# A change to a kernel

A Trainium2 kernel in Tile for eight cores. Each change is traced through the code before it is run; then its result is given, and at the end why.

## The inputs

From the reference program:

~~~python
D_MODEL = 2048
BATCH = 1
SEQ = 256
DEPTH = 1
DEC_BATCH = 1
DEC_SEQ = 256
PAST_LEN = 128
D_MIX = D_MODEL
W_RG = D_MIX // 2
RG_BLOCKS = 4
RG_BS = W_RG // RG_BLOCKS
RG_C = 8.0
CONV_W = 4
CONV_LEFT = 2
GLA_HEADS = 4
GLA_DV = (D_MIX - W_RG) // GLA_HEADS
GLA_DK = GLA_DV // 2
GK_RANK = 16
GATE_NORM = 16.0
CHUNK = 64
D_FF = 4 * D_MODEL
EPS = 1e-6
QK_W = GLA_HEADS * GLA_DK
V_W = GLA_HEADS * GLA_DV
P_IN = 2 * W_RG + 2 * QK_W + 2 * V_W + 2 * GK_RANK
kernel_name = 'hymba_style_rglru_gla_encoder'
_drawn_inputs = setup_float32
def setup_float32(seed: int = 0) -> dict:
    key = jax.random.key(0)
    ks = jax.random.split(key, 32)
    f32 = jnp.float32
    def nrm(k, shape, scale):
        return scale * jax.random.normal(k, shape, f32)
    def gain(k, n):
        return 1.0 + 0.05 * jax.random.normal(k, (DEPTH, n), f32)
    def lam(k):
        u = jax.random.uniform(k, (DEPTH, W_RG), f32, 0.9, 0.999)
        sg = u ** (1.0 / RG_C)
        return jnp.log(sg) - jnp.log1p(-sg)
    return {
        'x_prompt': jax.random.normal(ks[0], (BATCH, SEQ, D_MODEL), f32),
        'x_sample': jax.random.normal(ks[1], (DEC_BATCH, DEC_SEQ, D_MODEL), f32),
        'norm_mix_pre': gain(ks[2], D_MODEL),
        'w_in': nrm(ks[3], (DEPTH, D_MODEL, P_IN), D_MODEL ** -0.5),
        'rg_conv_w': nrm(ks[4], (DEPTH, CONV_W, W_RG), CONV_W ** -0.5),
        'rg_conv_b': nrm(ks[5], (DEPTH, W_RG), 0.02),
        'rg_a_w_fwd': nrm(ks[6], (DEPTH, RG_BLOCKS, RG_BS, RG_BS), RG_BS ** -0.5),
        'rg_a_b_fwd': nrm(ks[7], (DEPTH, W_RG), 0.02),
        'rg_i_w_fwd': nrm(ks[8], (DEPTH, RG_BLOCKS, RG_BS, RG_BS), RG_BS ** -0.5),
        'rg_i_b_fwd': nrm(ks[9], (DEPTH, W_RG), 0.02),
        'rg_lambda_fwd': lam(ks[10]),
        'rg_a_w_bwd': nrm(ks[11], (DEPTH, RG_BLOCKS, RG_BS, RG_BS), RG_BS ** -0.5),
        'rg_a_b_bwd': nrm(ks[12], (DEPTH, W_RG), 0.02),
        'rg_i_w_bwd': nrm(ks[13], (DEPTH, RG_BLOCKS, RG_BS, RG_BS), RG_BS ** -0.5),
        'rg_i_b_bwd': nrm(ks[14], (DEPTH, W_RG), 0.02),
        'rg_lambda_bwd': lam(ks[15]),
        'gla_gk_w_fwd': nrm(ks[16], (DEPTH, GK_RANK, QK_W), GK_RANK ** -0.5),
        'gla_gk_b_fwd': nrm(ks[17], (DEPTH, QK_W), 0.1),
        'gla_gk_w_bwd': nrm(ks[18], (DEPTH, GK_RANK, QK_W), GK_RANK ** -0.5),
        'gla_gk_b_bwd': nrm(ks[19], (DEPTH, QK_W), 0.1),
        'gla_norm': gain(ks[20], GLA_DV),
        'w_out': nrm(ks[21], (DEPTH, D_MIX, D_MODEL), D_MIX ** -0.5),
        'norm_mix_post': gain(ks[22], D_MODEL),
        'norm_ffn_pre': gain(ks[23], D_MODEL),
        'w_up': nrm(ks[24], (DEPTH, D_MODEL, D_FF), D_MODEL ** -0.5),
        'w_down': nrm(ks[25], (DEPTH, D_FF, D_MODEL), D_FF ** -0.5),
        'norm_ffn_post': gain(ks[26], D_MODEL),
    }
def setup_float32(seed=0):
    import zlib
    import numpy as np
    out = dict(_drawn_inputs(seed))
    spreads = {}
    factors = {'rg_a_b_fwd': 40.523,
     'rg_i_b_fwd': 23.885,
     'rg_a_b_bwd': 42.371,
     'rg_i_b_bwd': 21.993,
     'gla_gk_b_fwd': 3.536,
     'gla_gk_b_bwd': 3.623}
    for name, (base, spread) in spreads.items():
        noise = np.random.default_rng([zlib.crc32(name.encode()), seed]).standard_normal(out[name].shape)
        drawn = base * np.exp(spread * noise) if base else spread * noise
        out[name] = __import__('jax').numpy.asarray(drawn.astype(out[name].dtype))
    for name, factor in factors.items():
        out[name] = (out[name] * factor).astype(out[name].dtype)
    return out
def setup_inputs():
    return {k: jnp.asarray(v).astype(jnp.bfloat16) for k, v in setup_float32(0).items()}
~~~

## The kernel

This version passes the check below.

~~~python
import ml_dtypes
import numpy as np
import concourse.bass as bass
from concourse import mybir
F32 = mybir.dt.float32
BF = mybir.dt.bfloat16
ACT = mybir.ActivationFunctionType
OP = mybir.AluOpType
G8 = [list(range(8))]
D = 2048
EPS = 1e-6
NB = ("core_a", "core_b")
ALL = ("core_a", "core_b", "hbm")
def input_shard_spec():
    s = {
        "rg_conv_w": (None, None, NB),
        "rg_conv_b": (None, NB),
        "gla_gk_w_fwd": (None, None, NB),
        "gla_gk_w_bwd": (None, None, NB),
        "gla_gk_b_fwd": (None, NB),
        "gla_gk_b_bwd": (None, NB),
        "w_up": (None, None, ALL),
        "w_down": (None, ALL, None),
    }
    for d in ("fwd", "bwd"):
        s["rg_a_w_" + d] = (None, NB, None, None)
        s["rg_i_w_" + d] = (None, NB, None, None)
        s["rg_a_b_" + d] = (None, NB)
        s["rg_i_b_" + d] = (None, NB)
        s["rg_lambda_" + d] = (None, NB)
    return s
def _consts():
    ident = np.eye(128, dtype=np.float32)
    z = np.zeros((128, 136), np.float32)
    za = np.zeros((128, 132), np.float32)
    for p in range(128):
        r, t = p // 16, p % 16
        z[p, t * 8 + 7] = 1
        za[p, (r % 2) * 64 + t * 4 + 3] = 1
    mx = np.ones((128, 128), np.float32)
    my = np.zeros((128, 64), np.float32)
    for j in range(128):
        for i in range(128):
            if j // 64 == i // 64:
                mx[j, i] = 1.0 if i >= j else 0.0
        for i in range(64):
            my[j, i] = 1.0 if i <= j % 64 else 0.0
    i = np.arange(128)
    bs4 = (i[:, None] // 4 == i[None, :] // 4).astype(np.float32)
    bs8 = (i[:, None] // 8 == i[None, :] // 8).astype(np.float32)
    return np.concatenate([ident, mx, my, z, za, bs4, bs8], 1).astype(ml_dtypes.bfloat16)
def kernel(tc, ins, outs):
    nc = tc.nc
    V, S, P, T, Q = nc.vector, nc.scalar, nc.gpsimd, nc.tensor, nc.sync
    pid = nc.partition_id()
    n256 = (pid // 2) * 256
    n128 = (pid // 2) * 128
    s_id = pid & 1
    xs = [ins["x_prompt"], ins["x_sample"]]
    cm_d = nc.inline_tensor(_consts(), name="c_cm")
    ET = mybir.EngineType
    with tc.sbuf_pool(name="sb", bufs=1) as pool, tc.sbuf_pool(name="wk", bufs=2) as wk, \
            tc.psum_pool(name="pm", bufs=5) as pm, tc.psum_pool(name="pt", bufs=2) as pt, \
            tc.psum_pool(name="ps", bufs=1) as ps, \
            tc.manual_schedule(engines={ET.PE, ET.Activation, ET.DVE, ET.Pool, ET.SP}):
        def sb(shape, dt, name, tag=None):
            return pool.tile(shape, dt, name=name, tag=tag or name)
        def mm_tile():
            return pm.tile([128, 512], F32, name="mm")
        prm_r = [sb([12, 128], BF, "prm_r%d" % i) for i in range(2)]
        r0 = 0
        prm_ops = []
        def prow_load(ap, n):
            nonlocal r0
            prm_ops.append((r0, n, ap))
            r0 += n
            return r0 - n
        def rows(nm):
            return ins[nm][0].rearrange("(m c) -> m c", c=128)
        i_cw = prow_load(ins["rg_conv_w"][0].rearrange("j (m c) -> (j m) c", c=128), 8)
        i_cb = prow_load(rows("rg_conv_b"), 2)
        i_gkb, i_ab, i_lam = [], [], []
        for d in ("fwd", "bwd"):
            i_gkb.append(prow_load(rows("gla_gk_b_" + d), 1))
        for d in ("fwd", "bwd"):
            i_ab.append(prow_load(rows("rg_a_b_" + d), 2))
            prow_load(rows("rg_i_b_" + d), 2)
        for d in ("fwd", "bwd"):
            i_lam.append(prow_load(rows("rg_lambda_" + d), 2))
        assert r0 == 24
        idt = sb([128, 128], BF, "idt")
        P.dma_start(out=idt[:], in_=cm_d[:, 0:128])
        cmb = sb([128, 844], BF, "cmb")
        ident, maskX, maskY = idt[:], cmb[:, 128:256], cmb[:, 256:320]
        Z, ZA = cmb[:, 320:456], cmb[:, 456:588]
        w_in = ins["w_in"][0].rearrange("(k p) c -> p k c", p=128)
        def win(off, n, name, eng=Q, split=1):
            t = sb([128, 16, n], BF, name)
            for i in range(split):
                ks = slice(i * 16 // split, (i + 1) * 16 // split)
                eng.dma_start(out=t[:, ks], in_=w_in[:, ks, off])
            return t
        w_lr = win(slice(5120, 5152), 32, "w_lr", S)
        gkw = sb([32, 2, 128], BF, "gkw")
        V.memset(gkw[:], 0.0)
        prow = sb([16, 128], BF, "prow")
        P.dma_start(out=prow[:], in_=ins["norm_mix_pre"][0].rearrange("(r c) -> r c", c=128))
        P.dma_start(out=gkw[0:16, 0, :], in_=ins["gla_gk_w_fwd"][0])
        P.dma_start(out=gkw[16:32, 1, :], in_=ins["gla_gk_w_bwd"][0])
        for i, (a, n, ap) in enumerate(prm_ops):
            (S if i < 3 else P).dma_start(out=prm_r[a // 12][a % 12:a % 12 + n, :], in_=ap)
        rgw = [sb([128, 2, 256], BF, "rgw%d" % i) for i in range(4)]
        def load_rgw(i):
            nm = "rg_%s_w_%s" % (("a", "i")[i % 2], ("fwd", "bwd")[i // 2])
            Q.dma_start(out=rgw[i][:], in_=ins[nm][0, 0].rearrange("(k p) c -> p k c", p=128))
        x_sb = sb([128, 2, D], BF, "x_sb")
        def load_x(s):
            for a in range(2):
                Q.dma_start(out=x_sb[:, a, :], in_=xs[s][0, a * 128:(a + 1) * 128, :], cond=(s_id == s))
        load_x(0)
        load_x(1)
        w_rx = win(bass.ds(n256, 256), 256, "w_rx", S, 2)
        prow2 = sb([18, 128], BF, "prow2")
        Q.dma_start(out=prow2[0:16, :], in_=rows("norm_ffn_pre"))
        Q.dma_start(out=prow2[16:18, :], in_=rows("gla_norm"))
        w_qk = sb([128, 2, 16, 128], BF, "w_q")
        Q.dma_start(out=w_qk[:, 0], in_=w_in[:, :, bass.ds(n128 + 2048, 128)])
        for i in range(4):
            load_rgw(i)
        w_gt = win(bass.ds(n256 + 1024, 256), 256, "w_gt", Q, 2)
        Q.dma_start(out=w_qk[:, 1], in_=w_in[:, :, bass.ds(n128 + 2560, 128)])
        w_q, w_k = w_qk[:, 0], w_qk[:, 1]
        w_g = win(bass.ds(n256 + 4096, 256), 256, "w_g")
        w_v = win(bass.ds(n256 + 3072, 256), 256, "w_v")
        Q.dma_start(out=cmb[:, 128:844], in_=cm_d[:, 128:844])
        wpost = sb([128, 512], BF, "wpost")
        def load_wpost(j):
            Q.dma_start(out=wpost[j::4], in_=ins["norm_mix_post"][0:1, j * 512:(j + 1) * 512].to_broadcast([32, 512]))
        wfin = sb([128, 256], BF, "wfin")
        def load_wfin(j):
            Q.dma_start(out=wfin[j::8], in_=ins["norm_ffn_post"][0:1, j * 256:(j + 1) * 256].to_broadcast([16, 256]))
        xres = sb([128, 2, 512], BF, "xres")
        for s in range(2):
            Q.dma_start(out=xres[s * 64:s * 64 + 64, :, :],
                        in_=xs[s][0, bass.ds(pid * 32, 32), :].rearrange("(h t) (j f) -> (t j) h f", h=2, j=4))
            load_wpost(2 * s)
            load_wpost(2 * s + 1)
        w_o = sb([128, 4, D], BF, "w_o")
        wod = ins["w_out"][0]
        for h in range(2):
            Q.dma_start(out=w_o[:, 2 * h:2 * h + 2, :],
                        in_=wod[bass.ds(n256 + 1024 * h, 256), :].rearrange("(k p) c -> p k c", p=128))
        w_u = sb([128, 16, 1024], BF, "w_u")
        wud = ins["w_up"][0].rearrange("(k p) c -> p k c", p=128)
        def load_wu(eng, c):
            eng.dma_start(out=w_u[:, :, c * 256:(c + 1) * 256], in_=wud[:, :, c * 256:(c + 1) * 256])
        for c in range(2):
            load_wu(Q, c)
            for j in range(4):
                load_wfin(4 * c + j)
        epsb = sb([128, 1], F32, "epsb")
        V.memset(epsb[:], EPS)
        oneb = sb([128, 1], F32, "oneb")
        V.memset(oneb[:], 16.0 + 2.0 ** -19)
        dum = sb([128, 1], F32, "dum")
        S.activation(dum[:], epsb[:], ACT.Abs_reciprocal_sqrt)
        onesf = sb([128, 128], F32, "onesf")
        V.memset(onesf[:], 1.0)
        onesb = sb([128, 128], BF, "onesb")
        V.memset(onesb[:], 1.0)
        ones1 = sb([128, 256], F32, "ones1")
        V.memset(ones1[:], 1.0)
        PC = sb([128, 2, 257], F32, "PC")
        V.memset(PC[:, :, 0:1], 0.0)
        xp = sb([128, 2, 259], BF, "xp")
        V.memset(xp[:, :, 0:2], 0.0)
        V.memset(xp[:, :, 258:259], 0.0)
        warm = wk.tile([128, D], BF, name="part")
        V.memset(warm[:, 0:512], 0.0)
        pw = mm_tile()
        def warm_up(n):
            for _ in range(n):
                T.matmul(pw[:], warm[:, 0:128], warm[:, 0:512], start=True, stop=True)
        warm_up(4)
        identf = sb([128, 128], F32, "identf")
        V.tensor_copy(identf[:], ident)
        wpT = sb([128, 16], F32, "wpT")
        t0 = ps.tile([128, 16], BF, name="small")
        T.transpose(t0[:], prow[:], ident[0:16, 0:16])
        V.tensor_copy(wpT[:], t0[:])
        warm_up(4)
        xT = sb([128, 16, 256], BF, "xT")
        ss = sb([128, 4], F32, "ss")
        tps = [pm.tile([128, 4, 2, 128], BF, name="mm") for _ in range(4)]
        pl = pt.tile([32, 256], F32, name="tp")
        def squares(a, i):
            junk = wk.tile([128, D], BF, name="part")
            S.activation(junk[:, 0:1024], x_sb[:, a, i * 1024:(i + 1) * 1024], ACT.Square,
                         accum_out=ss[:, 2 * i + a:2 * i + a + 1])
        for a in range(2):
            ts = slice(a * 128, (a + 1) * 128)
            for g in range(4):
                for k in range(4):
                    kk = g * 4 + k
                    T.transpose(tps[g][:, k, a, :], x_sb[:, a, kk * 128:(kk + 1) * 128], ident)
                if g == 3:
                    for k in range(4):
                        kk = g * 4 + k
                        S.activation(xT[:, kk, ts], tps[g][:, k, a, :], ACT.Copy, scale=wpT[:, kk:kk + 1])
                else:
                    V.tensor_tensor(xT[:, g * 4:g * 4 + 4, ts], tps[g][:, :, a, :],
                                    wpT[:, g * 4:g * 4 + 4].unsqueeze(2).to_broadcast([128, 4, 128]), OP.mult)
            if a == 0:
                squares(0, 0)
        for a in range(2):
            ts = slice(a * 128, (a + 1) * 128)
            for k in range(16):
                T.matmul(pl[:, ts], w_lr[:, k, :], xT[:, k, ts], start=(k == 0), stop=(k == 15))
        squares(0, 1)
        squares(1, 0)
        junk = wk.tile([128, D], BF, name="part")
        xh = x_sb[:, 1, 1024:2048]
        V.tensor_tensor_reduce(junk[:, 0:1024], xh, xh, 1.0, 0.0, OP.mult, OP.add, ss[:, 3:4])
        V.tensor_tensor(ss[:, 0:2], ss[:, 0:2], ss[:, 2:4], OP.add)
        rt = sb([128, 2], F32, "rt")
        S.activation(rt[:], ss[:, 0:2], ACT.Abs_reciprocal_sqrt, bias=epsb[:], scale=1.0 / D)
        S.activation(dum[:], epsb[:], ACT.Exp)
        def proj(w, m0, m, ps_out):
            for k in range(16):
                T.matmul(ps_out, w[:, k, m0:m0 + m], xT[:, k, :], start=(k == 0), stop=(k == 15))
        def half(m):
            return slice(m * 256, (m + 1) * 256)
        px = [mm_tile() for _ in range(2)]
        prm = sb([128, 24], F32, "prm")
        def prm_load(i):
            t1 = ps.tile([128, 12], BF, name="small")
            T.transpose(t1[:], prm_r[i][:], ident[0:12, 0:12])
            V.tensor_copy(prm[:, i * 12:i * 12 + 12], t1[:])
        prm_load(0)
        dg = sb([128, 2, 128], F32, "dg")
        rbp = ps.tile([128, 256], F32, name="small")
        for a in range(2):
            V.tensor_scalar(dg[:, a, :], identf[:], rt[:, a:a + 1], None, OP.mult)
        for kb in range(2):
            for m in range(2):
                for k in range(kb * 8, kb * 8 + 8):
                    T.matmul(px[m][:, 0:256], w_rx[:, k, m * 128:(m + 1) * 128], xT[:, k, :], start=(k == 0), stop=(k == 15))
                if kb == 1 and m == 0:
                    for a in range(2):
                        T.matmul(rbp[:, a * 128:(a + 1) * 128], onesf[:], dg[:, a, :], start=True, stop=True)
                    rb = sb([128, 256], F32, "rb")
                    V.tensor_copy(rb[:], rbp[:])
        lrT = sb([32, 256], BF, "lrT")
        V.tensor_tensor(lrT[:], pl[:], rb[0:32, :], OP.mult)
        for m in range(2):
            V.tensor_tensor(xp[:, m, 2:258], px[m][:, 0:256], rb[:], OP.mult)
        cdg = sb([128, 8, 128], BF, "cdg")
        for i in range(8):
            V.tensor_scalar(cdg[:, i, :], ident, prm[:, i_cw + i:i_cw + i + 1], None, OP.mult)
        prm_load(1)
        hb_ = sb([128, 8], F32, "hb_")
        V.tensor_scalar(hb_[:], prm[:, i_ab[0]:i_ab[0] + 8], 0.5, None, OP.mult)
        pg = mm_tile()
        for d in range(2):
            T.matmul(pg[:, half(d)], gkw[:, d, :], lrT[:], start=True, stop=True)
        yb = sb([128, 516], F32, "yb")
        ya = sb([128, 516], F32, "ya")
        for d in range(2):
            V.tensor_scalar(yb[:, half(d)], pg[:, half(d)], prm[:, i_gkb[d]:i_gkb[d] + 1], None, OP.add)
        V.tensor_copy(yb[:, 512:516], prm[:, i_lam[0]:i_lam[0] + 4])
        S.activation(ya[:], yb[:], ACT.Abs)
        S.activation(ya[:], ya[:], ACT.Exp, scale=-1.0)
        S.activation(ya[:], ya[:], ACT.Ln, bias=1.0)
        S.activation(dum[:], epsb[:], ACT.Exp)
        pq = mm_tile()
        proj(w_q, 0, 128, pq[:, 0:256])
        pc = mm_tile()
        xc = sb([128, 2, 256], BF, "xc")
        for m in range(2):
            for j in range(4):
                T.matmul(pc[:, half(m)], cdg[:, j * 2 + m, :], xp[:, m, j:j + 256], start=(j == 0), stop=(j == 3))
        qk = sb([128, 2, 256], F32, "qk")
        V.scalar_tensor_tensor(qk[:, 0, :], pq[:, 0:256], 128 ** -0.5, rb[:], OP.mult, OP.mult)
        for m in range(2):
            V.tensor_scalar(xc[:, m, :], pc[:, half(m)], prm[:, i_cb + m:i_cb + m + 1], None, OP.add)
        V.scalar_tensor_tensor(yb[:], yb[:], 0.0, ya[:], OP.min, OP.subtract)
        hc = sb([128, 4], F32, "hc")
        V.tensor_scalar(hc[:], yb[:, 512:516], 4.0, None, OP.mult)
        for d in range(2):
            V.tensor_tensor_scan(PC[:, d, 1:257], ones1[:], yb[:, half(d)], 0.0, OP.mult, OP.add)
        Rr = sb([128, 2, 2, 128], F32, "Rr")
        refs = PC[:, :, 64:193:128].unsqueeze(3).to_broadcast([128, 2, 2, 128])
        P.tensor_tensor(Rr[:, 0], PC[:, 0, 1:257].rearrange("p (b t) -> p b t", b=2), refs[:, 0], OP.subtract)
        P.tensor_tensor(Rr[:, 1], refs[:, 1], PC[:, 1, 0:256].rearrange("p (b t) -> p b t", b=2), OP.subtract)
        cx = sb([128, 2, 2], F32, "cx")
        V.tensor_tensor(cx[:], PC[:, :, 128:193:64], PC[:, :, 64:129:64], OP.subtract)
        gz = sb([128, 2, 256], BF, "gz")
        gw = sb([128, 2, 256], BF, "gw")
        pgt0 = mm_tile()
        proj(w_gt, 0, 128, pgt0[:, 0:256])
        V.scalar_tensor_tensor(gz[:, 0, :], pgt0[:, 0:256], -1.0, rb[:], OP.mult, OP.mult)
        rg_all = sb([128, 12, 256], F32, "rg_all")
        a_t, rs_t, ix_t = rg_all[:, 0:4], rg_all[:, 4:8], rg_all[:, 8:12]
        ths = []
        th_all = sb([128, 4, 2, 256], F32, "th_all", tag="hall0")
        for c in range(4):
            d, m = c // 2, c % 2
            pr = mm_tile()
            th = th_all[:, c]
            for g in range(2):
                for k in range(2):
                    T.matmul(pr[:, half(g)], rgw[d * 2 + g][:, k, m * 128:(m + 1) * 128], xc[:, k, :],
                             start=(k == 0), stop=(k == 1))
            for g in range(2):
                S.activation(th[:, g, :], pr[:, half(g)], ACT.Tanh, scale=0.5,
                             bias=hb_[:, d * 4 + g * 2 + m:d * 4 + g * 2 + m + 1])
            ths.append(th)
            V.scalar_tensor_tensor(ix_t[:, c], th[:, 1, :], 1.0, xc[:, m, :], OP.add, OP.mult)
        for c in range(4):
            S.activation(a_t[:, c], ths[c][:, 0, :], ACT.Exp, scale=hc[:, c:c + 1], bias=hc[:, c:c + 1])
            P.tensor_tensor(rs_t[:, c], a_t[:, c], a_t[:, c], OP.mult)
        pgt1 = mm_tile()
        proj(w_gt, 128, 128, pgt1[:, 0:256])
        V.scalar_tensor_tensor(gz[:, 1, :], pgt1[:, 0:256], -1.0, rb[:], OP.mult, OP.mult)
        V.tensor_tensor(gw[:], gz[:], gz[:], OP.mult)
        V.tensor_scalar(gw[:], gw[:], 0.044715, 1.0, OP.mult, OP.add)
        V.tensor_tensor(gw[:], gw[:], gz[:], OP.mult)
        EF_t = sb([128, 2, 2, 256], F32, "EF", tag="hall0")
        EF = [EF_t[:, i] for i in range(2)]
        FF = [sb([128, 2, 256], BF, "FF%d" % i) for i in range(2)]
        FX = [[sb([128, 128], BF, "FX%d%d" % (i, d)) for d in range(2)] for i in range(2)]
        for i in range(2):
            S.activation(EF[i], Rr[:].rearrange("p d b t -> p d (b t)"), ACT.Exp, scale=(1.0 - 2 * i) / 16)
        S.activation(cx[:], cx[:], ACT.Exp, scale=1.0 / 16)
        def factors(i, eng):
            eng.tensor_tensor(FF[i][:], qk[:, i, :].unsqueeze(1).to_broadcast([128, 2, 256]), EF[i], OP.mult)
            for d in range(2):
                blk = 1 - d if i == 0 else d
                eng.tensor_scalar(FX[i][d][:], FF[i][:, d, blk * 128:blk * 128 + 128], cx[:, d, blk:blk + 1], None, OP.mult)
        factors(0, P)
        S.activation(gw[:], gw[:], ACT.Tanh, scale=-0.7978845608028654)
        sz = sb([128, 2, 256], BF, "sz")
        st = sb([128, 2, 256], BF, "st")
        psgs = []
        for m in range(2):
            psg = mm_tile()
            proj(w_g, m * 128, 128, psg[:, 0:256])
            psgs.append(psg)
        V.tensor_tensor(sz[:, 0, :], psgs[0][:, 0:256], rb[:], OP.mult)
        S.activation(st[:, 0, :], sz[:, 0, :], ACT.Tanh, scale=0.5)
        for c in range(4):
            V.scalar_tensor_tensor(ix_t[:, c], rs_t[:, c], 1.0, ix_t[:, c], OP.subtract, OP.mult)
        V.scalar_tensor_tensor(gw[:], gw[:], 1.0, gz[:], OP.add, OP.mult)
        V.tensor_tensor(sz[:, 1, :], psgs[1][:, 0:256], rb[:], OP.mult)
        S.activation(st[:, 1, :], sz[:, 1, :], ACT.Tanh, scale=0.5)
        S.activation(dum[:], epsb[:], ACT.Abs_reciprocal_sqrt)
        for m in range(2):
            S.activation(rs_t[:, m::2], rs_t[:, m::2], ACT.Abs_reciprocal_sqrt, scale=-16.0, bias=oneb[:])
        bsum = sb([128, 128], F32, "bsum")
        V.tensor_copy(bsum[:], cmb[:, 588:716])
        bsum8 = sb([128, 128], F32, "bsum8")
        V.tensor_copy(bsum8[:], cmb[:, 716:844])
        prm2 = sb([128, 18], F32, "prm2")
        t2_ = ps.tile([128, 18], BF, name="small")
        T.transpose(t2_[:], prow2[:], ident[0:18, 0:18])
        V.tensor_copy(prm2[:], t2_[:])
        wfT = prm2[:, 0:16]
        gnh = sb([128, 2], F32, "gnh")
        V.tensor_scalar(gnh[:], prm2[:, 16:18], 0.5, None, OP.mult)
        pk = mm_tile()
        proj(w_k, 0, 128, pk[:, 0:256])
        V.scalar_tensor_tensor(st[:], st[:], 1.0, sz[:], OP.add, OP.mult)
        V.tensor_tensor(qk[:, 1, :], pk[:, 0:256], rb[:], OP.mult)
        factors(1, V)
        A = [sb([128, 256], BF, "A%d" % j) for j in range(2)]
        mm = lambda o, l, r: T.matmul(o, l, r, start=True, stop=True)
        def scores(blk):
            qF, kF, qB, kB = [FF[i][:, d, blk * 128:(blk + 1) * 128] for d, i in ((0, 0), (0, 1), (1, 0), (1, 1))]
            pa = pt.tile([128, 192], F32, name="tp")
            mm(pa[:, 64:128], kF, qF[:, 64:128])
            mm(pa[0:64, 0:64], kF[:, 0:64], qF[:, 0:64])
            mm(pa[64:128, 0:64], kB[:, 64:128], qB[:, 0:64])
            mm(pa[0:64, 128:192], kB[:, 0:64], qB[:, 0:64])
            mm(pa[64:128, 128:192], kB[:, 64:128], qB[:, 64:128])
            t2 = wk.tile([128, 64], BF, name="t2")
            dst = A[blk][:, blk * 128:(blk + 1) * 128]
            V.tensor_tensor(dst, pa[:, 0:128], maskX, OP.mult)
            V.tensor_tensor(t2[:], pa[:, 128:192], maskY, OP.mult)
            for h in range(2):
                dq = A[blk][h * 64:h * 64 + 64, blk * 128 + h * 64:blk * 128 + h * 64 + 64]
                V.tensor_tensor(dq, dq, t2[h * 64:h * 64 + 64, :], OP.add)
        vt = sb([128, 2, 256], BF, "vt")
        def vproj(a):
            pv = mm_tile()
            for k in range(16):
                T.matmul(pv[:, 0:256], xT[:, k, a * 128:(a + 1) * 128], w_v[:, k, :], start=(k == 0), stop=(k == 15))
            S.activation(vt[:, a, :], pv[:, 0:256], ACT.Copy, scale=rt[:, a:a + 1])
        us = {}
        def rg_u(d, m):
            c = d * 2 + m
            us[d, m] = wk.tile([128, 256], F32, name="u_", bufs=4)
            P.tensor_tensor(us[d, m][:], ix_t[:, c], rs_t[:, c], OP.mult)
        def rg_scan(m):
            for d in range(2):
                u, a_ = us[d, m], a_t[:, d * 2 + m]
                if d == 0:
                    V.tensor_tensor_scan(u[:], a_, u[:], 0.0, OP.mult, OP.add)
                else:
                    V.tensor_tensor_scan(u[:, ::-1], a_[:, ::-1], u[:, ::-1], 0.0, OP.mult, OP.add)
            hm = wk.tile([128, 256], F32, name="hsum")
            V.tensor_tensor(hm[:], us[0, m][:], us[1, m][:], OP.add)
            return hm
        mixT = sb([128, 4, 2, 8, 16], BF, "mixT")
        def tok(ap):
            return ap.rearrange("p (s h t) -> p s h t", s=8, h=2)
        def mix(i):
            return mixT[:, i, :, :, :].rearrange("p h s t -> p s h t")
        for m in range(2):
            for d in range(2):
                rg_u(d, m)
        vproj(0)
        hm0 = rg_scan(0)
        scores(0)
        scores(1)
        for d in range(2):
            j, i = (0, 1) if d == 0 else (1, 0)
            pa = mm_tile()
            T.matmul(pa[:, 0:128], FX[1][d][:], FX[0][d][:], start=True, stop=True)
            S.copy(A[j][:, i * 128:(i + 1) * 128], pa[:, 0:128])
        vproj(1)
        V.tensor_tensor(mix(0), tok(hm0[:]), tok(gw[:, 0, :]), OP.mult)
        hm1 = rg_scan(1)
        V.tensor_tensor(mix(1), tok(hm1[:]), tok(gw[:, 1, :]), OP.mult)
        po = mm_tile()
        for m in range(2):
            for j in range(2):
                T.matmul(po[:, half(m)], vt[:, j, m * 128:(m + 1) * 128], A[j][:], start=(j == 0), stop=(j == 1))
        osq = sb([128, 2, 256], BF, "osq")
        S.activation(osq[:], po[:].rearrange("p (m t) -> p m t", m=2), ACT.Square)
        pcsA = [mm_tile() for _ in range(4)] + [pt.tile([128, 256], F32, name="tp")]
        def wout(pcs, h, ks, c):
            lo, hi = ((0, 512), (512, 1024), (1024, 1536), (1536, 1792), (1792, 2048))[c]
            for k in ks:
                T.matmul(pcs[c][:, 0:hi - lo], mixT[:, k, h, :, :].rearrange("p s t -> p (s t)"),
                         w_o[:, k, lo:hi], start=(k == 0), stop=(k == 3))
        for c in range(5):
            wout(pcsA, 0, (0,), c)
        pss = ps.tile([128, 256], F32, name="small")
        for m in range(2):
            T.matmul(pss[:], onesb[:], osq[:, m, :], start=(m == 0), stop=(m == 1))
        ro = sb([128, 256], F32, "ro")
        S.activation(ro[:], pss[:], ACT.Abs_reciprocal_sqrt, scale=1.0 / 256, bias=epsb[:])
        for c in range(5):
            wout(pcsA, 0, (1,), c)
        og = sb([128, 2, 256], F32, "og")
        for m in range(2):
            V.scalar_tensor_tensor(og[:, m, :], po[:, half(m)], gnh[:, m:m + 1], st[:, m, :], OP.mult, OP.mult)
        for m in range(2):
            V.tensor_tensor(mix(2 + m), tok(og[:, m, :]), tok(ro[:]), OP.mult)
        w_d = [sb([128, 8, 512], BF, "w_d%d" % c, tag=("w_gt", "w_g", "w_v", "xT")[c]) for c in range(4)]
        wdd = ins["w_down"][0].rearrange("(k p) c -> p k c", p=128)
        def load_wd(eng, c):
            eng.dma_start(out=w_d[c][:], in_=wdd[:, :, c * 512:(c + 1) * 512])
        x1 = sb([128, 4, 256], F32, "x1")
        e2 = sb([128, 4], F32, "e2")
        hall = [sb([128, 4096], BF, "hall%d" % h, tag=("hall0", "rg_all")[h]) for h in range(2)]
        rcvm_t = sb([128, 2, D], BF, "rcvm", tag="w_q")
        uT = sb([128, 8, 2, 256], BF, "uT", tag="x_sb")
        def evac(i, out, in_):
            if i % 2:
                S.copy(out, in_)
            else:
                V.tensor_copy(out, in_)
        def a2a(cc, rcv, part, sem):
            return cc.remote_dma_broadcast_einops(rcv, part, remote_sem=sem,
                                                  rearrange="R (S t) f -> S (R t) f", sizes={"t": 16})
        pieces = ((0, 1), (1, 1), (2, 2))
        def hpiece(h, i):
            q0, nq = pieces[i]
            return hall[h][:, q0 * 1024:(q0 + nq) * 1024].rearrange("p (r f) -> p r f", r=8)
        def keep_warm(n, rhs):
            pw = mm_tile()
            for _ in range(n):
                T.matmul(pw[:], ident, rhs, start=True, stop=True)
        with tc.collective(replica_groups=G8, shared_outs=[rcvm_t[:], hall[0][:], hall[1][:]], sems=10) as cc:
            sems = list(cc.sems)
            pmx = {}
            def mid_sel(h, js):
                if h not in pmx:
                    pmx[h] = pt.tile([128, 512], F32, name="tp")
                for j in js:
                    T.matmul(pmx[h][:], ZA[:, 3 - j:131 - j], rcvm_t[:, h, j * 512:(j + 1) * 512],
                             start=(j == 0), stop=(j == 3))
            def finish_mid(h):
                s1 = wk.tile([128, 1], F32, name="s1")
                jk = wk.tile([128, 512], BF, name="jk")
                S.activation(jk[:], pmx[h][:], ACT.Square, accum_out=s1[:])
                tm = wk.tile([128, 512], F32, name="tm")
                V.tensor_tensor(tm[:], pmx[h][:], wpost[:], OP.mult)
                yield
                pst = ps.tile([128, 1], F32, name="small")
                T.matmul(pst[:], bsum[:], s1[:], start=True, stop=True)
                r1 = wk.tile([128, 1], F32, name="r1")
                S.activation(r1[:], pst[:], ACT.Abs_reciprocal_sqrt, scale=1.0 / D, bias=epsb[:])
                x1b = wk.tile([128, 512], BF, name="x1b")
                hT = sb([128, 4, 4, 32], BF, "hT%d" % h)
                incs = []
                def xpart(i):
                    q0, nq = pieces[i]
                    cs = slice(q0 * 128, (q0 + nq) * 128)
                    V.scalar_tensor_tensor(x1b[:, cs], tm[:, cs], r1[:], xres[:, h, cs], OP.mult, OP.add)
                xpart(0)
                xpart(1)
                yield
                for i, (q0, nq) in enumerate(pieces):
                    tp = pt.tile([128, 2, 128], BF, name="tp")
                    for q in range(nq):
                        T.transpose(tp[:, q, :], x1b[:, (q0 + q) * 128:(q0 + q + 1) * 128], ident)
                    V.tensor_tensor(hT[:, q0:q0 + nq].rearrange("p q j s -> p q j s"),
                                    tp[:, 0:nq].rearrange("p q (s j) -> p q j s", j=4),
                                    wfT.rearrange("p (j q) -> p q j", j=4)[:, q0:q0 + nq].unsqueeze(3)
                                    .to_broadcast([128, nq, 4, 32]), OP.mult)
                    incs.append(cc.remote_dma_broadcast_einops(
                        hpiece(h, i), hT[:, q0:q0 + nq].rearrange("p q j s -> p (q j s)"),
                        remote_sem=sems[4 + 3 * h + i], repeat="R p f -> S p R f"))
                    if i == 0:
                        xpart(2)
                    yield
                x1h = sb([128, 512], F32, "x1h%d" % h, tag=("qk", "Rr")[h])
                V.scalar_tensor_tensor(x1h[:], tm[:], r1[:], xres[:, h, :], OP.mult, OP.add)
                for s in range(2):
                    for c in range(2):
                        Q.dma_start(out=x1[c::2, h * 2 + s, :], in_=x1h[s * 64:s * 64 + 64, c * 256:(c + 1) * 256])
                yield
                for i in range(3):
                    cc.wait_inc(sems[4 + 3 * h + i], incs[i], acquire=[hpiece(h, i)])
                yield
            def stat_mid():
                s2 = wk.tile([128, 4], F32, name="s2")
                jk = wk.tile([128, 512], BF, name="jk")
                for b in range(4):
                    S.activation(jk[:, 0:256], x1[:, b, :], ACT.Square, accum_out=s2[:, b:b + 1])
                    if b == 1:
                        yield
                yield
                pst2 = ps.tile([128, 4], F32, name="small")
                T.matmul(pst2[:], bsum8[:], s2[:], start=True, stop=True)
                ms = wk.tile([128, 4], F32, name="ms")
                V.tensor_scalar(ms[:], pst2[:], 1.0 / D, EPS, OP.mult, OP.add)
                V.tensor_tensor(ms[:], ms[:], ms[:], OP.mult)
                V.tensor_scalar(e2[:], ms[:], EPS, None, OP.mult)
            fin0 = finish_mid(0)
            part = wk.tile([128, D], BF, name="part")
            incA = []
            cutsA = ((0, 1024), (1024, 1536), (1536, 2048))
            for c in range(5):
                wout(pcsA, 0, (2, 3), c)
                lo, hi = ((0, 512), (512, 1024), (1024, 1536), (1536, 1792), (1792, 2048))[c]
                evac((0, 1, 0, 0, 1)[c], part[:, lo:hi], pcsA[c][:, 0:hi - lo])
                if c in (1, 2, 4):
                    i = len(incA)
                    cs = slice(*cutsA[i])
                    incA.append(a2a(cc, rcvm_t[:, 0, cs], part[:, cs], sems[i]))
            for i in range(3):
                cc.wait_inc(sems[i], incA[i], acquire=[rcvm_t[:, 0, cutsA[i][0]:cutsA[i][1]]])
            partB = wk.tile([128, D], BF, name="part")
            def fillB():
                for c in range(4):
                    pcs = mm_tile()
                    for k in range(4):
                        T.matmul(pcs[:], mixT[:, k, 1, :, :].rearrange("p s t -> p (s t)"),
                                 w_o[:, k, c * 512:(c + 1) * 512], start=(k == 0), stop=(k == 3))
                        if k == 3:
                            evac(0 if c == 0 else 1, partB[:, c * 512:(c + 1) * 512], pcs[:])
                        yield
            fB = fillB()
            def fill(n):
                k = 0
                for _ in fB:
                    k += 1
                    if k == n:
                        return
                keep_warm(n - k, w_o[:, 0, 0:512])
            fill(8)
            mid_sel(0, range(4))
            next(fin0)
            fill(2)
            next(fin0)
            fill(2)
            next(fin0)
            fill(2)
            next(fin0)
            fill(2)
            next(fin0)
            incB = a2a(cc, rcvm_t[:, 1], partB[:], sems[3])
            load_wu(P, 2)
            load_wu(P, 3)
            next(fin0)
            cc.wait_inc(sems[3], incB, acquire=[rcvm_t[:, 1]])
            next(fin0, None)
            def up(pu, h, f, i):
                q0, nq = pieces[i]
                hp = hpiece(h, i)
                for q in range(nq):
                    for j in range(4):
                        T.matmul(pu[:, 0:256], w_u[:, j * 4 + q0 + q, f * 128:(f + 1) * 128],
                                 hp[:, :, q * 128 + j * 32:q * 128 + j * 32 + 32].rearrange("p r (s t) -> p s r t", s=2),
                                 start=(q0 + q + j == 0), stop=(q0 + q + j == 6))
            def up_out(pu, h, f):
                rl = wk.tile([128, 256], F32, name="rl")
                S.activation(rl, pu[:, 0:256], ACT.Relu)
                V.tensor_tensor(uT[:, f, h, :], rl, rl, OP.mult)
            fin1 = finish_mid(1)
            stm = stat_mid()
            pus = [mm_tile() for _ in range(4)]
            fill(3)
            for i in range(2):
                for f in range(4):
                    up(pus[f], 0, f, i)
            mid_sel(1, range(4))
            next(fin1)
            for f in range(4):
                up(pus[f], 0, f, 2)
                up_out(pus[f], 0, f)
                next(fin1)
            next(fin1)
            next(fin1)
            for c in range(4):
                load_wd(P, c)
            for h in range(2):
                if h == 1:
                    next(fin1, None)
                for f in range(4 if h == 0 else 0, 8):
                    pu = mm_tile()
                    for i in range(3):
                        up(pu, h, f, i)
                    up_out(pu, h, f)
                    if h == 1 and f > 4:
                        next(stm, None)
        rcvd_t = [sb([128, 2, D], BF, "rcvd%d" % h, tag=("w_rx", "w_q")[h]) for h in range(2)]
        yall = sb([128, 4, 8, 256], BF, "yall", tag="w_o")
        with tc.collective(replica_groups=G8, shared_outs=[rcvd_t[0][:], rcvd_t[1][:], yall[:]], sems=13) as cc:
            sems = list(cc.sems)
            waits = {}
            pfs = {}
            outd = [outs[i][0].rearrange("(r h t) (j f) -> h (t j) r f", h=2, t=16, j=8) for i in range(2)]
            def down(h, s, hooks):
                part = wk.tile([128, D], BF, name="part")
                b = h * 2 + s
                last = b == 3
                rcv = rcvd_t[h][:, s]
                waits[b] = []
                cuts = ((0, 512), (512, 1024), (1024, 1536), (1536, 1792), (1792, 2048)) if last else \
                    ((0, 512), (512, 1024), (1024, 1536), (1536, 2048))
                sent = 0
                for c, (lo, hi) in enumerate(cuts):
                    pd = mm_tile()
                    for k in range(8):
                        T.matmul(pd[:, 0:hi - lo], uT[:, k, h, s * 128:(s + 1) * 128],
                                 w_d[lo // 512][:, k, lo % 512:lo % 512 + hi - lo], start=(k == 0), stop=(k == 7))
                        if k == 6:
                            for fn in hooks.get(c + 0.5, ()):
                                fn()
                    evac((0, 1, 1, 0, 1)[c] if last else c, part[:, lo:hi], pd[:, 0:hi - lo])
                    if last and c in (1, 3, 4):
                        sem = sems[3 + (1, 3, 4).index(c)]
                        cs = slice(sent, hi)
                        waits[b].append((sem, a2a(cc, rcv[:, cs], part[:, cs], sem), rcv[:, cs]))
                        sent = hi
                    elif not last and c == 3:
                        rv = rcv.rearrange("p (r f) -> p r f", r=8)
                        waits[b].append((sems[b], cc.remote_dma_broadcast_einops(
                            rv, part[:], remote_sem=sems[b],
                            rearrange="R (S t) (j f) -> S (t j) R f", sizes={"t": 16, "j": 8}), rcv))
                    for fn in hooks.get(c, ()):
                        fn()
            def reduce_(b):
                for sem, n_, ap in waits[b]:
                    cc.wait_inc(sem, n_, acquire=[ap])
                rcv = rcvd_t[b // 2][:, b % 2]
                if b == 3:
                    pf = pt.tile([128, 256], F32, name="tp")
                    for j in range(8):
                        T.matmul(pf[:], Z[:, 7 - j:135 - j], rcv[:, j * 256:(j + 1) * 256], start=(j == 0), stop=(j == 7))
                        if j == 3:
                            keep_warm(3, w_d[0][:, 0, :])
                    f_ = pf[:]
                else:
                    ta, tb = [wk.tile([128, 512], F32, name="tm") for _ in range(2)]
                    V.tensor_tensor(ta[:], rcv[:, 0:512], rcv[:, 512:1024], OP.add)
                    V.tensor_tensor(tb[:], rcv[:, 1024:1536], rcv[:, 1536:2048], OP.add)
                    V.tensor_tensor(ta[:], ta[:], tb[:], OP.add)
                    fs = wk.tile([128, 256], F32, name="rl")
                    V.tensor_tensor(fs[:], ta[:, 0:256], ta[:, 256:512], OP.add)
                    f_ = fs[:]
                s1 = wk.tile([128, 1], F32, name="s1")
                jk = wk.tile([128, 512], BF, name="jk")
                S.activation(jk[:, 0:256], f_, ACT.Square, accum_out=s1[:])
                tmf = wk.tile([128, 256], F32, name="tmf")
                V.tensor_tensor(tmf[:], f_, wfin[:], OP.mult)
                pfs[b] = s1, tmf
            def norm(b):
                s1, tmf = pfs[b]
                pst = ps.tile([128, 1], F32, name="small")
                T.matmul(pst[:], bsum8[:], s1[:], start=True, stop=True)
                r1 = wk.tile([128, 1], F32, name="r1")
                S.activation(r1[:], pst[:], ACT.Abs_reciprocal_sqrt, scale=1.0 / D, bias=e2[:, b:b + 1])
                y = wk.tile([128, 256], BF, name="y")
                V.scalar_tensor_tensor(y[:], tmf[:], r1[:], x1[:, b, :], OP.mult, OP.add)
                pfs[b] = y
            def send(b):
                y = pfs[b]
                n_ = 4 if b == 3 else 1
                pfs[b] = []
                for i in range(n_):
                    rw = slice(i * 128 // n_, (i + 1) * 128 // n_)
                    dst = yall[rw, b]
                    pfs[b].append((sems[6 + b + i], cc.remote_dma_broadcast_einops(
                        dst, y[rw, :], remote_sem=sems[6 + b + i], repeat="R p f -> S p R f"), dst, rw))
            def store(b, engs=(Q, S)):
                for i, (sem, n_, dst, rw) in enumerate(pfs[b]):
                    cc.wait_inc(sem, n_, acquire=[dst])
                    engs[i % 2].dma_start(out=outd[b % 2][b // 2][rw], in_=dst)
            L = lambda fn, b: (lambda: fn(b))
            down(0, 0, {})
            down(0, 1, {1: [L(reduce_, 0)], 2: [L(norm, 0)]})
            send(0)
            down(1, 0, {1: [L(reduce_, 1), L(store, 0)], 2: [L(norm, 1)]})
            send(1)
            down(1, 1, {0: [L(reduce_, 2)], 1.5: [L(store, 1)], 2.5: [L(norm, 2), L(send, 2)]})
            store(2, (S, S))
            reduce_(3)
            norm(3)
            send(3)
            store(3)
~~~

## The check

Each version is built for the chip and then run in the instruction-level simulator with its race detector on. The run must end, and the outputs must be finite and agree with the reference within bounds. A version can fail by a data race, a semaphore race, a deadlock, NaN or inf, wrong values, a read of memory that it has not written, or a refusal by the build. The simulator fills memory that was never written with NaN and refuses most reads of bytes that still belong to an earlier tile. Tile gives a tile its slot at its first write; tiles of one tag take their slots in the order in which the code first writes them, while other ready work may be reordered; a deadlock over slots is found when the kernel is built.

## Change 1, to the kernel above

~~~diff
--- before.py
+++ after.py
@@ -241,6 +241,9 @@
         rbp = ps.tile([128, 256], F32, name="small")
         for a in range(2):
             V.tensor_scalar(dg[:, a, :], identf[:], rt[:, a:a + 1], None, OP.mult)
+        cdg = sb([128, 8, 128], BF, "cdg")
+        for i in range(8):
+            V.tensor_scalar(cdg[:, i, :], ident, prm[:, i_cw + i:i_cw + i + 1], None, OP.mult)
         for kb in range(2):
             for m in range(2):
                 for k in range(kb * 8, kb * 8 + 8):
@@ -252,14 +255,8 @@
                     V.tensor_copy(rb[:], rbp[:])
         lrT = sb([32, 256], BF, "lrT")
         V.tensor_tensor(lrT[:], pl[:], rb[0:32, :], OP.mult)
-        for m in range(2):
-            V.tensor_tensor(xp[:, m, 2:258], px[m][:, 0:256], rb[:], OP.mult)
-        cdg = sb([128, 8, 128], BF, "cdg")
-        for i in range(8):
-            V.tensor_scalar(cdg[:, i, :], ident, prm[:, i_cw + i:i_cw + i + 1], None, OP.mult)
+        V.tensor_tensor(xp[:, 0, 2:258], px[0][:, 0:256], rb[:], OP.mult)
         prm_load(1)
-        hb_ = sb([128, 8], F32, "hb_")
-        V.tensor_scalar(hb_[:], prm[:, i_ab[0]:i_ab[0] + 8], 0.5, None, OP.mult)
         pg = mm_tile()
         for d in range(2):
             T.matmul(pg[:, half(d)], gkw[:, d, :], lrT[:], start=True, stop=True)
@@ -269,6 +266,9 @@
             V.tensor_scalar(yb[:, half(d)], pg[:, half(d)], prm[:, i_gkb[d]:i_gkb[d] + 1], None, OP.add)
         V.tensor_copy(yb[:, 512:516], prm[:, i_lam[0]:i_lam[0] + 4])
         S.activation(ya[:], yb[:], ACT.Abs)
+        V.tensor_tensor(xp[:, 1, 2:258], px[1][:, 0:256], rb[:], OP.mult)
+        hb_ = sb([128, 8], F32, "hb_")
+        V.tensor_scalar(hb_[:], prm[:, i_ab[0]:i_ab[0] + 8], 0.5, None, OP.mult)
         S.activation(ya[:], ya[:], ACT.Exp, scale=-1.0)
         S.activation(ya[:], ya[:], ACT.Ln, bias=1.0)
         S.activation(dum[:], epsb[:], ACT.Exp)
@@ -390,11 +390,14 @@
                 dq = A[blk][h * 64:h * 64 + 64, blk * 128 + h * 64:blk * 128 + h * 64 + 64]
                 V.tensor_tensor(dq, dq, t2[h * 64:h * 64 + 64, :], OP.add)
         vt = sb([128, 2, 256], BF, "vt")
-        def vproj(a):
-            pv = mm_tile()
-            for k in range(16):
-                T.matmul(pv[:, 0:256], xT[:, k, a * 128:(a + 1) * 128], w_v[:, k, :], start=(k == 0), stop=(k == 15))
-            S.activation(vt[:, a, :], pv[:, 0:256], ACT.Copy, scale=rt[:, a:a + 1])
+        def vproj(a, n=1):
+            w = 256 // n
+            for i in range(n):
+                pv = mm_tile()
+                for k in range(16):
+                    T.matmul(pv[:, 0:w], xT[:, k, a * 128:(a + 1) * 128], w_v[:, k, i * w:(i + 1) * w],
+                             start=(k == 0), stop=(k == 15))
+                S.activation(vt[:, a, i * w:(i + 1) * w], pv[:, 0:w], ACT.Copy, scale=rt[:, a:a + 1])
         us = {}
         def rg_u(d, m):
             c = d * 2 + m
@@ -427,24 +430,26 @@
             pa = mm_tile()
             T.matmul(pa[:, 0:128], FX[1][d][:], FX[0][d][:], start=True, stop=True)
             S.copy(A[j][:, i * 128:(i + 1) * 128], pa[:, 0:128])
-        vproj(1)
+        vproj(1, 2)
         V.tensor_tensor(mix(0), tok(hm0[:]), tok(gw[:, 0, :]), OP.mult)
         hm1 = rg_scan(1)
         V.tensor_tensor(mix(1), tok(hm1[:]), tok(gw[:, 1, :]), OP.mult)
-        po = mm_tile()
-        for m in range(2):
-            for j in range(2):
-                T.matmul(po[:, half(m)], vt[:, j, m * 128:(m + 1) * 128], A[j][:], start=(j == 0), stop=(j == 1))
-        osq = sb([128, 2, 256], BF, "osq")
-        S.activation(osq[:], po[:].rearrange("p (m t) -> p m t", m=2), ACT.Square)
+        po_t = [mm_tile(), pt.tile([128, 256], F32, name="tp")]
         pcsA = [mm_tile() for _ in range(4)] + [pt.tile([128, 256], F32, name="tp")]
         def wout(pcs, h, ks, c):
             lo, hi = ((0, 512), (512, 1024), (1024, 1536), (1536, 1792), (1792, 2048))[c]
             for k in ks:
                 T.matmul(pcs[c][:, 0:hi - lo], mixT[:, k, h, :, :].rearrange("p s t -> p (s t)"),
                          w_o[:, k, lo:hi], start=(k == 0), stop=(k == 3))
-        for c in range(5):
-            wout(pcsA, 0, (0,), c)
+        osq = sb([128, 2, 256], BF, "osq")
+        po = []
+        for m in range(2):
+            po.append(po_t[m])
+            for j in range(2):
+                T.matmul(po[m][:, 0:256], vt[:, j, m * 128:(m + 1) * 128], A[j][:], start=(j == 0), stop=(j == 1))
+            S.activation(osq[:, m, :], po[m][:, 0:256], ACT.Square)
+            for c in range(3 * m, 3 + 2 * m):
+                wout(pcsA, 0, (0,), c)
         pss = ps.tile([128, 256], F32, name="small")
         for m in range(2):
             T.matmul(pss[:], onesb[:], osq[:, m, :], start=(m == 0), stop=(m == 1))
@@ -454,7 +459,7 @@
             wout(pcsA, 0, (1,), c)
         og = sb([128, 2, 256], F32, "og")
         for m in range(2):
-            V.scalar_tensor_tensor(og[:, m, :], po[:, half(m)], gnh[:, m:m + 1], st[:, m, :], OP.mult, OP.mult)
+            V.scalar_tensor_tensor(og[:, m, :], po[m][:, 0:256], gnh[:, m:m + 1], st[:, m, :], OP.mult, OP.mult)
         for m in range(2):
             V.tensor_tensor(mix(2 + m), tok(og[:, m, :]), tok(ro[:]), OP.mult)
         w_d = [sb([128, 8, 512], BF, "w_d%d" % c, tag=("w_gt", "w_g", "w_v", "xT")[c]) for c in range(4)]
@@ -482,24 +487,27 @@
             pw = mm_tile()
             for _ in range(n):
                 T.matmul(pw[:], ident, rhs, start=True, stop=True)
-        with tc.collective(replica_groups=G8, shared_outs=[rcvm_t[:], hall[0][:], hall[1][:]], sems=10) as cc:
+        with tc.collective(replica_groups=G8, shared_outs=[rcvm_t[:], hall[0][:], hall[1][:]], sems=11) as cc:
             sems = list(cc.sems)
             pmx = {}
             def mid_sel(h, js):
                 if h not in pmx:
-                    pmx[h] = pt.tile([128, 512], F32, name="tp")
+                    pmx[h] = [pt.tile([128, 256], F32, name="tp") for _ in range(2)]
                 for j in js:
-                    T.matmul(pmx[h][:], ZA[:, 3 - j:131 - j], rcvm_t[:, h, j * 512:(j + 1) * 512],
-                             start=(j == 0), stop=(j == 3))
+                    for i in range(2):
+                        T.matmul(pmx[h][i][:], ZA[:, 3 - j:131 - j], rcvm_t[:, h, j * 512 + i * 256:j * 512 + i * 256 + 256],
+                                 start=(j == 0), stop=(j == 3))
             def finish_mid(h):
-                s1 = wk.tile([128, 1], F32, name="s1")
+                s1 = wk.tile([128, 2], F32, name="s1m")
                 jk = wk.tile([128, 512], BF, name="jk")
-                S.activation(jk[:], pmx[h][:], ACT.Square, accum_out=s1[:])
                 tm = wk.tile([128, 512], F32, name="tm")
-                V.tensor_tensor(tm[:], pmx[h][:], wpost[:], OP.mult)
+                for i in range(2):
+                    S.activation(jk[:, half(i)], pmx[h][i][:], ACT.Square, accum_out=s1[:, i:i + 1])
+                    V.tensor_tensor(tm[:, half(i)], pmx[h][i][:], wpost[:, half(i)], OP.mult)
                 yield
                 pst = ps.tile([128, 1], F32, name="small")
-                T.matmul(pst[:], bsum[:], s1[:], start=True, stop=True)
+                for i in range(2):
+                    T.matmul(pst[:], bsum[:], s1[:, i:i + 1], start=(i == 0), stop=(i == 1))
                 r1 = wk.tile([128, 1], F32, name="r1")
                 S.activation(r1[:], pst[:], ACT.Abs_reciprocal_sqrt, scale=1.0 / D, bias=epsb[:])
                 x1b = wk.tile([128, 512], BF, name="x1b")
@@ -522,7 +530,7 @@
                                     .to_broadcast([128, nq, 4, 32]), OP.mult)
                     incs.append(cc.remote_dma_broadcast_einops(
                         hpiece(h, i), hT[:, q0:q0 + nq].rearrange("p q j s -> p (q j s)"),
-                        remote_sem=sems[4 + 3 * h + i], repeat="R p f -> S p R f"))
+                        remote_sem=sems[5 + 3 * h + i], repeat="R p f -> S p R f"))
                     if i == 0:
                         xpart(2)
                     yield
@@ -533,7 +541,7 @@
                         Q.dma_start(out=x1[c::2, h * 2 + s, :], in_=x1h[s * 64:s * 64 + 64, c * 256:(c + 1) * 256])
                 yield
                 for i in range(3):
-                    cc.wait_inc(sems[4 + 3 * h + i], incs[i], acquire=[hpiece(h, i)])
+                    cc.wait_inc(sems[5 + 3 * h + i], incs[i], acquire=[hpiece(h, i)])
                 yield
             def stat_mid():
                 s2 = wk.tile([128, 4], F32, name="s2")
@@ -552,16 +560,16 @@
             fin0 = finish_mid(0)
             part = wk.tile([128, D], BF, name="part")
             incA = []
-            cutsA = ((0, 1024), (1024, 1536), (1536, 2048))
+            cutsA = ((0, 512), (512, 1024), (1024, 1536), (1536, 2048))
             for c in range(5):
                 wout(pcsA, 0, (2, 3), c)
                 lo, hi = ((0, 512), (512, 1024), (1024, 1536), (1536, 1792), (1792, 2048))[c]
                 evac((0, 1, 0, 0, 1)[c], part[:, lo:hi], pcsA[c][:, 0:hi - lo])
-                if c in (1, 2, 4):
+                if c != 3:
                     i = len(incA)
                     cs = slice(*cutsA[i])
                     incA.append(a2a(cc, rcvm_t[:, 0, cs], part[:, cs], sems[i]))
-            for i in range(3):
+            for i in range(4):
                 cc.wait_inc(sems[i], incA[i], acquire=[rcvm_t[:, 0, cutsA[i][0]:cutsA[i][1]]])
             partB = wk.tile([128, D], BF, name="part")
             def fillB():
@@ -581,22 +589,23 @@
                     if k == n:
                         return
                 keep_warm(n - k, w_o[:, 0, 0:512])
-            fill(8)
-            mid_sel(0, range(4))
+            fill(6)
+            mid_sel(0, (0, 1))
+            mid_sel(0, (2, 3))
+            next(fin0)
+            fill(3)
             next(fin0)
             fill(2)
             next(fin0)
             fill(2)
             next(fin0)
-            fill(2)
+            fill(3)
             next(fin0)
-            fill(2)
-            next(fin0)
-            incB = a2a(cc, rcvm_t[:, 1], partB[:], sems[3])
+            incB = a2a(cc, rcvm_t[:, 1], partB[:], sems[4])
             load_wu(P, 2)
             load_wu(P, 3)
             next(fin0)
-            cc.wait_inc(sems[3], incB, acquire=[rcvm_t[:, 1]])
+            cc.wait_inc(sems[4], incB, acquire=[rcvm_t[:, 1]])
             next(fin0, None)
             def up(pu, h, f, i):
                 q0, nq = pieces[i]
~~~

### Trace

1. Hunks in order.
 - `cdg` and its eight DVE writes move above the `w_rx` loop.
 - The `xp` pair is split and `hb_` moves. `xp[:, 0]` stays early. `xp[:, 1]` and `hb_` now follow `S.activation(ya[:], yb[:], ACT.Abs)`.
 - `vproj(a, n=1)` gains column pieces, and `vproj(1, 2)` uses two "mm" tiles.
 - `po` becomes two tiles, one "mm" and one "tp". The k=0 `wout` calls are interleaved with the `po` products, and `og` reads `po[m]`.
 - `pmx[h]` becomes two "tp" tiles, and `s1` becomes a [128, 2] tile tagged "s1m".
 - `sems` goes from 10 to 11, and the indices of the h pieces and of B shift by one.
 - `cutsA` has four pieces, and the `fill` counts change.

2. `cdg` early. It reads `prm[:, i_cw + i...]`, with `i_cw` = 0, so columns 0..7. Is `prm` written by then? `prm_load(0)` writes columns 0..11 above the new place, on the same DVE queue, and Tile tracks the read-after-write. The only PE work that could wait on these eight instructions is `rbp`, which needs `dg`, and `dg` precedes `cdg`. The copy `V.tensor_copy(rb[:], rbp[:])` follows `cdg` on DVE, but nothing in `cdg` depends on PE work after `prm_load(0)`. No cycle arises.

3. `xp[:, 1]` and `hb_` late. `hb_` reads `prm[:, 12:20]`: the row count is 8 + 2 + 1 + 1 = 12, so `i_ab[0]` = 12. `prm_load(1)` writes 12..23 earlier. The first reader of `hb_` is the Tanh in the c loop, far below. `xp[:, 1]` is first read by the convolution matmuls into `pc`, which come after it in the code. The borders of `xp` are set by memsets at the top.
 Does holding `px[1]` longer block a "mm" slot? The tiles concerned are at most px0, px1, pg, pq and pc: five, which equals `bufs=5`, and so no more than five of them are live together. The older `tps` tiles were read before the `px` results were consumed. The DVE write of `xp[:, 1]` waits on `pg` only through the `yb` lines ahead of it, and `pg` needs `lrT`, which is earlier on DVE. Every wait points backwards.

4. `vproj(1, 2)`. w = 128; i=0 covers columns 0..127 and i=1 covers 128..255 of `w_v` and `vt[:, 1]`, so the whole row is written. Each `pv` has its own bank, with start at k=0 and stop at k=15. ACT reads each with `rt[:, 1:2]`. `vproj(0)` keeps n=1 and w=256, as before.

5. `po` and `pcsA` slots. Order of first writes on PE: po0 (mm), pcsA0, pcsA1, pcsA2 (mm, from `range(0, 3)`), po1 (tp), pcsA3 (mm), pcsA4 (tp, from `range(3, 5)`). That is five "mm" and two "tp", exactly the bufs. Do earlier tenants leave? The "mm" tenants `pa` and `pv` are read by ACT copies issued before the `osq` squares. The "tp" tenants from `scores(0)` and `scores(1)` are read by DVE before `mix(0)`. Neither needs later PE work.
 Can `wout(..., (0,), c)` before po1 hang? It needs `mixT[:, 0]`, written by DVE from `hm0` and `gw`, none of which needs po1. `og` needs `ro`, which needs `pss`, which needs both `osq` halves; these are all PE and ACT work before `og`. The k=1 round precedes `og` in the PE order and needs only `mix(1)`. The chain is acyclic.

6. Accumulation bits. The Trainium skill's PSUM page says a `first_mm` matmul clears the bits of its whole bank across the quadrants it writes. The interleaved groups sit in separate tiles, and the pool pads each to a bank, so po1's start leaves pcsA0..2 alone. Each c gets start only at k=0 and stop at k=3, and each c is opened once. The same applies to `pmx[h][0]` and `pmx[h][1]`: in `mid_sel`, j=0 starts both and j=3 stops both, even when split as (0, 1) and (2, 3). Columns j*512 + i*256 cover 0..2047 without overlap.

7. "tp" slots for `pmx`. At `mid_sel(0)` the tenants are po1 (last read by `og` on DVE) and pcsA4 (last read by `evac(1, ...)` on ACT), both issued earlier. After the first `next(fin0)`, both `pmx[0]` tiles have their Square and wpost readers, so the transposes can take the slots. For h=1, the last tenants are fin0's transpose tiles, whose DVE readers come before `mid_sel(1, range(4))`. The first `next(fin1)` then supplies the readers of that pair before any fin1 transpose.

8. `finish_mid` statistics. `half(0)` is 0..255 and `half(1)` is 256..511, so `jk` and `tm` are fully written. `s1[:, 0:1]` and `s1[:, 1:2]` are both written by `accum_out` before the two `pst` matmuls, which add them. Sum over 512 columns then over the group: the same quantity as before. Each bank is read by ACT and DVE, and that page reports two engines on one bank as a collision. Does anything keep them apart? Tile serializes same-bank pairs of two engines within a tensor, so the pair is ordered. "s1m" adds a few bytes; `s1` remains in `reduce_`.

9. Semaphores. A uses 0..3, B uses 4, and the h pieces use 5 + 3h + i, so 5..7 and 8..10. The highest is 10 with `sems=11`. Increments and waits use the same expression, and each index carries one broadcast.

10. `cutsA`. Sends occur at c = 0, 1, 2, 4 with i = 0, 1, 2, 3. Piece (1536, 2048) goes after c=4, when both 1536:1792 and 1792:2048 are evacuated. Piece (0, 512) goes after c=0's evac of 0:512. The waits loop over four pieces and acquire all of `rcvm_t[:, 0]`.

11. `fill` totals: 6 + 3 + 2 + 2 + 3 = 16, equal to the 4 × 4 yields of `fillB`. The 16th yield comes after the evac at c=3, k=3, so `partB` is whole before `incB`. If the sum had been 15, the last 512 columns would have been sent unwritten, but it is 16. `next(fin0)` runs five times before `incB`, then a sixth (DMAs to `x1`) and a seventh (waits on 5..7), so `up` still reads acquired pieces.

12. Weighing. No step left a fault. The riskiest new access is the doubled `pmx` pair occupying both "tp" slots; it closes because `og` and the c=4 `evac` read the earlier tenants first, and the first `next(fin0)` frees the pair before any transpose. The remaining doubt is behaviour of the collective helpers with one more piece, whose shape 512 was already used. The forecast is a pass.

Verdict before the run: it passes the check (chance of passing: 88 in 100).

### Result

The version passed the check.

## Why change 1 passed

A near version read memory that it had not written, or went out of bounds:

~~~text
concourse.bass_interp.WorkerFailure: Worker process crashed during simulation: 1 (exit code 1), 2 (exit code 1), 3 (exit code 1), 4 (exit code 1), 5 (exit code 1), 6 (exit code 1), 7 (exit code 1), 8 (exit code 1)
Worker 1 raised RuntimeError: Attempt to read data for sbuf tensor part_794 (id: 103) accessed memory that's partially uninitialized
(The other workers' errors are in this exception's `raised`, and on stderr.)
~~~

From that version to this one:

~~~diff
--- before.py
+++ after.py
@@ -600,5 +600,5 @@
             fill(2)
             next(fin0)
-            fill(2)
+            fill(3)
             next(fin0)
             incB = a2a(cc, rcvm_t[:, 1], partB[:], sems[4])
~~~

The easiest place to break is `incB = a2a(cc, rcvm_t[:, 1], partB[:], sems[4])`. It sends all of `partB`, but `partB` is written only as far as the `fill` calls have advanced `fillB` in program order.

`fillB` yields once per (c, k), 4 × 4 = 16 times, and the `evac` of block c stands just before the k == 3 yield. The write of columns 1536..2047 therefore needs the sixteenth resumption. Here the calls before `incB` are 6 + 3 + 2 + 2 + 3 = 16, so the last evac precedes the send; Tile can then order the send after it.

The near version differs only in `fill(2)` where this one has `fill(3)`: 6 + 3 + 2 + 2 + 2 = 15. The last matmul and evac are then emitted only by the later `fill(3)`, after the send. The message's partially uninitialized `part_794` is a tile named "part"; `partB` is the only one of that name whose write the differing line moves past a read, so it is `partB`.

The rule comes from the code: a generator's writes exist only once it is advanced past them. The first kernel was protected by 8 + 2 + 2 + 2 + 2 = 16. The changed bank layouts and semaphore indices also held in this simulator run; no chip run is shown.

The trace in hindsight. Step 11 decided it: it summed 16 and said that with 15 "the last 512 columns would have been sent unwritten", which the near run bears out.

Two side claims are false. Step 2: "The only PE work that could wait on these eight instructions is `rbp`". The convolution matmuls into `pc` read `cdg`; `rbp` reads `dg`. Step 5: "`og` needs `ro`". `og` reads `po[m]`, `gnh` and `st`; `ro` is first read by `mix(2 + m)`. Neither alters the finding, since the order stays acyclic.

The pass settles step 12's doubt about one more piece for the collective helpers in the simulator.

To carry over. When a change re-deals how a generator's steps are spread between other code, sum the steps consumed before the first read of the generator's output, and check that its last write lies within that count.
